# Attention value product: high and low probability halves streamed through one wide matmul, plus helpers for the same form elsewhere

A Trainium2 kernel in Tile, reviewed for correctness before it was run.

## The reference

~~~python
import jax, jax.numpy as jnp
from jax import lax
import numpy as np
D_MODEL = 1024
BATCH = 1
SEQ = 128
DEPTH = 2
DEC_BATCH = 1
DEC_SEQ = 1024
PAST_LEN = 256
GRID_W = 64
N_EVEN = (DEPTH + 1) // 2
N_ODD = DEPTH // 2
EPS = 1e-6
H_RET = 4
DK_RET = D_MODEL // 8
DV_RET = 2 * DK_RET
RET_CHUNK = 128
POOL_WINDOWS = (2, 4, 8, 16)
N_POOL_GROUPS = 4
POOL_WIDTH = D_MODEL // 2
POOL_GROUP_DIM = POOL_WIDTH // N_POOL_GROUPS
EVEN_IN = 2 * H_RET * DK_RET + 2 * H_RET * DV_RET + POOL_WIDTH
EVEN_MIX = H_RET * DV_RET + POOL_WIDTH
HEAD_DIM = 128
N_HEADS = D_MODEL // HEAD_DIM
KV_HEADS = 2
Q_BLOCK = 128
ROPE_BASE = 10000.0
ROPE_PAIRS = HEAD_DIM // 4
QKV_OUT = (N_HEADS + 2 * KV_HEADS) * HEAD_DIM
D_FF = -(-8 * D_MODEL // (3 * 256)) * 256
kernel_name = "hybrid_retpool_gqa_diffusion_step"
def rmsnorm(x, gain):
    x32 = x.astype(jnp.float32)
    y = x32 * lax.rsqrt(jnp.mean(x32 * x32, axis=-1, keepdims=True) + EPS)
    return y.astype(x.dtype) * gain
def swiglu(h, w_in, w_out):
    a, b = jnp.split(h @ w_in, 2, axis=-1)
    return (jax.nn.silu(a) * b) @ w_out
def retention_chunked(q, k, v, log_gamma, s0):
    B, T, H, DK = q.shape
    DV = v.shape[-1]
    nc = T // RET_CHUNK
    dt = q.dtype
    n = jnp.arange(RET_CHUNK, dtype=jnp.float32)
    diff = n[:, None] - n[None, :]
    dmask = jnp.where(diff[None] >= 0, jnp.exp(jnp.maximum(diff, 0.0)[None] * log_gamma[:, None, None]), 0.0).astype(dt)
    xi = jnp.exp((n + 1.0)[:, None] * log_gamma[None, :]).astype(dt)
    zeta = jnp.exp((RET_CHUNK - 1.0 - n)[:, None] * log_gamma[None, :]).astype(dt)
    chunk_decay = jnp.exp(RET_CHUNK * log_gamma).astype(dt)
    def to_chunks(a):
        return a.reshape(B, nc, RET_CHUNK, H, a.shape[-1]).transpose(1, 0, 2, 3, 4)
    def step(s, inp):
        qc, kc, vc = inp
        scores = jnp.einsum('bnhd,bmhd->bhnm', qc, kc) * dmask[None]
        inner = jnp.einsum('bhnm,bmhe->bnhe', scores, vc)
        cross = jnp.einsum('bnhd,bhde->bnhe', qc * xi[None, :, :, None], s)
        s_new = s * chunk_decay[None, :, None, None] + jnp.einsum('bmhd,bmhe->bhde', kc * zeta[None, :, :, None], vc)
        return s_new, inner + cross
    s_fin, out = lax.scan(step, s0.astype(dt), (to_chunks(q), to_chunks(k), to_chunks(v)))
    out = out.transpose(1, 0, 2, 3, 4).reshape(B, T, H, DV)
    return out, s_fin
def multiscale_pool(u, pool_w, pool_scale):
    B, T, _ = u.shape
    ug = u.reshape(B, T, N_POOL_GROUPS, POOL_GROUP_DIM)
    csum = jnp.cumsum(ug.astype(jnp.float32), axis=1)
    P = jnp.concatenate([jnp.zeros((B, 1, N_POOL_GROUPS, POOL_GROUP_DIM), jnp.float32), csum], axis=1)
    half = jnp.array([w // 2 for w in POOL_WINDOWS], jnp.int32)
    t = jnp.arange(T, dtype=jnp.int32)
    lo = jnp.clip(t[:, None] - half[None, :], 0, T)
    hi = jnp.clip(t[:, None] + half[None, :], 0, T)
    gidx = jnp.arange(N_POOL_GROUPS, dtype=jnp.int32)[None, :]
    cnt = (hi - lo).astype(jnp.float32)[None, :, :, None]
    mean = (P[:, hi, gidx, :] - P[:, lo, gidx, :]) / cnt
    d = mean.astype(u.dtype) - ug
    out = jnp.einsum('btgc,gcd->btgd', d, pool_w).reshape(B, T, POOL_WIDTH)
    return out * pool_scale
def ret_pool_mixer(h, w_in, decay_logit, gn_gain, pool_w, pool_scale, w_out, s0_f, s0_b):
    B, T, _ = h.shape
    proj = h @ w_in
    sizes = np.cumsum([H_RET * DK_RET, H_RET * DK_RET, H_RET * DV_RET, H_RET * DV_RET])
    q, k, v, g, u = jnp.split(proj, [int(s) for s in sizes], axis=-1)
    q = q.reshape(B, T, H_RET, DK_RET) * (DK_RET ** -0.5)
    k = k.reshape(B, T, H_RET, DK_RET)
    v = v.reshape(B, T, H_RET, DV_RET)
    lg = jax.nn.log_sigmoid(decay_logit.astype(jnp.float32))
    o_f, s_f = retention_chunked(q, k, v, lg[0], s0_f)
    o_b, s_b = retention_chunked(q[:, ::-1], k[:, ::-1], v[:, ::-1], lg[1], s0_b)
    y = (o_f + o_b[:, ::-1]).astype(jnp.float32)
    mu = jnp.mean(y, axis=-1, keepdims=True)
    var = jnp.mean(jnp.square(y - mu), axis=-1, keepdims=True)
    y = ((y - mu) * lax.rsqrt(var + EPS)).astype(h.dtype).reshape(B, T, H_RET * DV_RET) * gn_gain
    ret_out = jax.nn.silu(g) * y
    pool_out = multiscale_pool(u, pool_w, pool_scale)
    out = jnp.concatenate([ret_out, pool_out], axis=-1) @ w_out
    return out, s_f, s_b
def axial_rope(x):
    T = x.shape[1]
    rows = T // GRID_W
    r = jnp.repeat(jnp.arange(rows, dtype=jnp.float32), GRID_W)
    cl = jnp.tile(jnp.arange(GRID_W, dtype=jnp.float32), rows)
    freqs = ROPE_BASE ** (-jnp.arange(ROPE_PAIRS, dtype=jnp.float32) / ROPE_PAIRS)
    def rot(xh, pos):
        ang = pos[:, None] * freqs[None, :]
        cos = jnp.cos(ang).astype(x.dtype)[None, :, None, :]
        sin = jnp.sin(ang).astype(x.dtype)[None, :, None, :]
        x1, x2 = xh[..., :ROPE_PAIRS], xh[..., ROPE_PAIRS:]
        return jnp.concatenate([x1 * cos - x2 * sin, x2 * cos + x1 * sin], axis=-1)
    hd2 = HEAD_DIM // 2
    return jnp.concatenate([rot(x[..., :hd2], r), rot(x[..., hd2:], cl)], axis=-1)
def block_attention(q, k, v):
    B, S, _, D = q.shape
    G = N_HEADS // KV_HEADS
    nb = S // Q_BLOCK
    qb = q.reshape(B, nb, Q_BLOCK, KV_HEADS, G, D).transpose(1, 0, 2, 3, 4, 5)
    scale = HEAD_DIM ** -0.5
    def one_block(qblk):
        s = jnp.einsum('bqkgd,btkd->bkgqt', qblk, k).astype(jnp.float32) * scale
        p = jax.nn.softmax(s, axis=-1).astype(v.dtype)
        return jnp.einsum('bkgqt,btkd->bqkgd', p, v)
    out = lax.map(one_block, qb)
    return out.transpose(1, 0, 2, 3, 4, 5).reshape(B, S, N_HEADS * D)
def attn_project(h, w_qkv, q_gain, k_gain):
    B, T, _ = h.shape
    q, k, v = jnp.split(h @ w_qkv, [N_HEADS * HEAD_DIM, (N_HEADS + KV_HEADS) * HEAD_DIM], axis=-1)
    q = rmsnorm(q.reshape(B, T, N_HEADS, HEAD_DIM), q_gain)
    k = rmsnorm(k.reshape(B, T, KV_HEADS, HEAD_DIM), k_gain)
    v = v.reshape(B, T, KV_HEADS, HEAD_DIM)
    return q, k, v
def setup_inputs(seed: int = 0) -> dict:
    key = jax.random.key(seed)
    ks = jax.random.split(key, 24)
    nrm = lambda k, shape, s: jax.random.normal(k, shape, jnp.float32) * s
    base_gamma = 1.0 - 2.0 ** (-5.0 - jnp.arange(H_RET, dtype=jnp.float32))
    base_logit = jnp.log(base_gamma / (1.0 - base_gamma))
    return {
        "x_prompt": nrm(ks[0], (BATCH, SEQ, D_MODEL), 1.0),
        "x_sample": nrm(ks[1], (DEC_BATCH, DEC_SEQ, D_MODEL), 1.0),
        "state_ret": nrm(ks[2], (DEC_BATCH, N_EVEN, 2, H_RET, DK_RET, DV_RET), 0.5),
        "cache_k": nrm(ks[3], (DEC_BATCH, N_ODD, PAST_LEN, KV_HEADS, HEAD_DIM), 1.0),
        "cache_v": nrm(ks[4], (DEC_BATCH, N_ODD, PAST_LEN, KV_HEADS, HEAD_DIM), 1.0),
        "c": nrm(ks[5], (DEC_BATCH, D_MODEL), 1.0),
        "c_ctx": nrm(ks[6], (D_MODEL,), 1.0),
        "w_ada": nrm(ks[7], (DEPTH, D_MODEL, 6 * D_MODEL), 0.5 * D_MODEL ** -0.5),
        "b_ada": nrm(ks[8], (DEPTH, 6 * D_MODEL), 0.02),
        "norm_gain": 1.0 + nrm(ks[9], (DEPTH, 4, D_MODEL), 0.05),
        "w_ffn_in": nrm(ks[10], (DEPTH, D_MODEL, 2 * D_FF), D_MODEL ** -0.5),
        "w_ffn_out": nrm(ks[11], (DEPTH, D_FF, D_MODEL), D_FF ** -0.5),
        "w_in_even": nrm(ks[12], (N_EVEN, D_MODEL, EVEN_IN), D_MODEL ** -0.5),
        "ret_decay_logit": base_logit[None, None, :] + nrm(ks[13], (N_EVEN, 2, H_RET), 0.1),
        "ret_gn_gain": 1.0 + nrm(ks[14], (N_EVEN, H_RET * DV_RET), 0.05),
        "pool_w": nrm(ks[15], (N_EVEN, N_POOL_GROUPS, POOL_GROUP_DIM, POOL_GROUP_DIM), POOL_GROUP_DIM ** -0.5),
        "pool_scale": 1.0 + nrm(ks[16], (N_EVEN, POOL_WIDTH), 0.1),
        "w_out_even": nrm(ks[17], (N_EVEN, EVEN_MIX, D_MODEL), EVEN_MIX ** -0.5),
        "w_qkv": nrm(ks[18], (N_ODD, D_MODEL, QKV_OUT), D_MODEL ** -0.5),
        "q_norm_gain": 1.0 + nrm(ks[19], (N_ODD, HEAD_DIM), 0.05),
        "k_norm_gain": 1.0 + nrm(ks[20], (N_ODD, HEAD_DIM), 0.05),
        "w_o": nrm(ks[21], (N_ODD, N_HEADS * HEAD_DIM, D_MODEL), (N_HEADS * HEAD_DIM) ** -0.5),
    }
def reference(x_prompt, x_sample, state_ret, cache_k, cache_v, c, c_ctx, w_ada, b_ada, norm_gain,
              w_ffn_in, w_ffn_out, w_in_even, ret_decay_logit, ret_gn_gain, pool_w, pool_scale,
              w_out_even, w_qkv, q_norm_gain, k_norm_gain, w_o):
    xp, xs = x_prompt, x_sample
    new_ret, new_k, new_v = [], [], []
    for i in range(DEPTH):
        j = i // 2
        mod_p = (jax.nn.silu(c_ctx)[None, :] @ w_ada[i] + b_ada[i])[:, None, :]
        mod_s = (jax.nn.silu(c) @ w_ada[i] + b_ada[i])[:, None, :]
        sh1p, sc1p, g1p, sh2p, sc2p, g2p = jnp.split(mod_p, 6, axis=-1)
        sh1s, sc1s, g1s, sh2s, sc2s, g2s = jnp.split(mod_s, 6, axis=-1)
        hp = rmsnorm(xp, norm_gain[i, 0]) * (1.0 + sc1p) + sh1p
        hs = rmsnorm(xs, norm_gain[i, 0]) * (1.0 + sc1s) + sh1s
        if i % 2 == 0:
            zeros = jnp.zeros((xp.shape[0], H_RET, DK_RET, DV_RET), xp.dtype)
            op, sf, sb = ret_pool_mixer(hp, w_in_even[j], ret_decay_logit[j], ret_gn_gain[j], pool_w[j],
                                        pool_scale[j], w_out_even[j], zeros, zeros)
            new_ret.append(jnp.stack([sf, sb], axis=1))
            os_, _, _ = ret_pool_mixer(hs, w_in_even[j], ret_decay_logit[j], ret_gn_gain[j], pool_w[j],
                                       pool_scale[j], w_out_even[j], state_ret[:, j, 0], state_ret[:, j, 1])
        else:
            qp, kp, vp = attn_project(hp, w_qkv[j], q_norm_gain[j], k_norm_gain[j])
            op = block_attention(qp, kp, vp) @ w_o[j]
            new_k.append(kp)
            new_v.append(vp)
            qs, ksl, vs = attn_project(hs, w_qkv[j], q_norm_gain[j], k_norm_gain[j])
            qs, ksl = axial_rope(qs), axial_rope(ksl)
            k_all = jnp.concatenate([cache_k[:, j], ksl], axis=1)
            v_all = jnp.concatenate([cache_v[:, j], vs], axis=1)
            os_ = block_attention(qs, k_all, v_all) @ w_o[j]
        xp = xp + g1p * rmsnorm(op, norm_gain[i, 1])
        xs = xs + g1s * rmsnorm(os_, norm_gain[i, 1])
        fp = swiglu(rmsnorm(xp, norm_gain[i, 2]) * (1.0 + sc2p) + sh2p, w_ffn_in[i], w_ffn_out[i])
        fs = swiglu(rmsnorm(xs, norm_gain[i, 2]) * (1.0 + sc2s) + sh2s, w_ffn_in[i], w_ffn_out[i])
        xp = xp + g2p * rmsnorm(fp, norm_gain[i, 3])
        xs = xs + g2s * rmsnorm(fs, norm_gain[i, 3])
    new_state_ret = jnp.stack(new_ret, axis=1)
    new_cache_k = jnp.stack(new_k, axis=1)
    new_cache_v = jnp.stack(new_v, axis=1)
    return (xp, xs, new_state_ret, new_cache_k, new_cache_v)
_drawn_inputs = setup_inputs
def setup_inputs(seed=0):
    import zlib
    import numpy as np
    out = dict(_drawn_inputs(seed))
    spreads = {}
    factors = {'state_ret': 8.0, 'ret_gn_gain': 5.157, 'q_norm_gain': 8.0}
    for name, (base, spread) in spreads.items():
        noise = np.random.default_rng([zlib.crc32(name.encode()), seed]).standard_normal(out[name].shape)
        drawn = base * np.exp(spread * noise) if base else spread * noise
        out[name] = __import__('jax').numpy.asarray(drawn.astype(out[name].dtype))
    for name, factor in factors.items():
        out[name] = (out[name] * factor).astype(out[name].dtype)
    return out
~~~

## The kernel before

This version passed the check below.

Parts that the change does not touch are left out, as marked.

~~~python
import math
from contextlib import ExitStack
import numpy as np
import concourse.bass as bass
import concourse.tile as tile
from concourse import mybir
from concourse._compat import with_exitstack
F32 = mybir.dt.float32
F32R = mybir.dt.float32r
ACTF = mybir.ActivationFunctionType
ALU = mybir.AluOpType
AX = mybir.AxisListType
D = 1024
KD = 8
NT = 9
NG = 3
GT = 384
EPS = 1e-6
DFF = 2816
NF = 22
NPRO = 5
NCH = (2, 3, 4, 3, 3, 3, 4)
SCALE = 128.0 ** -0.5
WIN = (2, 4, 8, 16)
UPAD = 1176
C_ID, C_COL, C_RAT, C_SET, C_ROPE = 0, 128, 132, 196, 708
C_ALL = 708 + 2048
def shape_constants():
# ... lines 29 to 33 left out
    i = np.arange(8)
    for g, w in enumerate(WIN):
        h = w // 2
        c[:, C_RAT + 16 * g:C_RAT + 16 * g + 8] = (w / np.minimum(w, i + h)).astype(np.float32)
# ... lines 38 to 43 left out
    for t in range(8):
        tok = np.arange(128) + 128 * t
        for half, pos in enumerate((tok // 64, tok % 64)):
            ang = pos.astype(np.float32)[:, None] * fr[None, :]
            co, si = np.cos(ang), np.sin(ang)
# ... lines 49 to 55 left out
def hybrid_step_kernel(ctx: ExitStack, tc: tile.TileContext, a: dict, outs: list):
# ... lines 57 to 59 left out
    base = ctx.enter_context(tc.tile_pool(name="base", bufs=1))
    psp = ctx.enter_context(tc.tile_pool(name="psp", bufs=1, space=bass.MemoryType.PSUM))
    drp = ctx.enter_context(tc.tile_pool(name="drp", bufs=1, space=bass.MemoryType.DRAM))
    RR = base.tile([128, 26624], F32R, name="RR")
    O = base.tile([128, KD, NT * 128], F32, name="O")
    RAW = base.tile([128, 2, 1024], F32, name="RAW")
    XGT = base.tile([128, 5248], F32, name="XGT")
    XG, T = XGT[:, 0:4096], XGT[:, 4096:5248]
    CT = base.tile([128, 196], F32, name="CT")
    CV = base.tile([128, 64], F32, name="CV")
    modT = base.tile([128, 2, 48, 2], F32, name="modT")
    SC = base.tile([128, 4, KD, 2], F32, name="SC")
    SM = base.tile([128, 64], F32, name="SM")
    PW = base.tile([128, 96 + 16 + 64], F32, name="PW")
    PS = psp.tile([128, 4096], F32, name="PS")
    pool1, pool2 = {}, {}
    def open_mid1(dt):
        if pool1:
            pool1.pop("cm").__exit__(None, None, None)
        cm = tc.tile_pool(name=f"mid1{dt == F32R}", bufs=1, side="left", reuse_waits="tile")
        pool1["cm"] = cm
        return cm.__enter__().tile([128, 5120], dt, name=f"MID1{dt == F32R}")
    def open_mid2(dt):
        if pool2:
            pool2.pop("cm").__exit__(None, None, None)
        cm = tc.tile_pool(name=f"mid2{dt == F32R}", bufs=1, side="right", reuse_waits="tile")
        pool2["cm"] = cm
        return cm.__enter__().tile([128, 4096], dt, name=f"MID2{dt == F32R}")
    M1 = open_mid1(F32)
    M2 = open_mid2(F32)
    ident = CT[:, C_ID:C_ID + 128]
    nhalf = PW[:, 56:64]
    SV = PW[:, 96:112]
    ones = PW[:, 112:176].rearrange("p (d r) -> p d r", d=2)
    def bank(i, n=1):
        return PS[:, i * 512:(i + n) * 512]
    def h_hi(g):
        return RR[:, g * 6144:g * 6144 + 3072].rearrange("p (k t) -> p k t", k=KD)
    def h_lo(g):
        return RR[:, g * 6144 + 3072:g * 6144 + 6144].rearrange("p (k t) -> p k t", k=KD)
    def h_unit(u):
        b = RR[:, u * 2048:(u + 1) * 2048]
        return b[:, 0:1024], b[:, 1024:2048]
    mid2r = {}
    def w_unit(i):
        if i < 4:
            b = RR[:, 18432 + i * 2048:18432 + (i + 1) * 2048]
        else:
            b = mid2r["t"][:, (i - 4) * 2048:(i - 3) * 2048]
        return b[:, 0:1024], b[:, 1024:2048]
    def w_pair(i):
        b = RR[:, 18432 + i * 2048:18432 + (i + 2) * 2048]
        return (b[:, 0:2048].rearrange("p (k f) -> p k f", k=KD),
                b[:, 2048:4096].rearrange("p (k f) -> p k f", k=KD))
    def tok(t):
        return O[:, :, t * 128:(t + 1) * 128]
    ring = {"raw": 0, "sm": 0, "t": 0, "raws": [RAW[:, 0], RAW[:, 1]]}
    def sm(n=1):
        i = ring["sm"]
        if i + n > 64:
            i = 0
        ring["sm"] = i + n
        return SM[:, i:i + n]
    def raw():
        rs = ring["raws"]
        ring["raw"] += 1
        return rs[ring["raw"] % len(rs)]
    def split(hi, lo, src):
        nc.scalar.copy(hi, src)
        nc.vector.tensor_sub(lo, src, hi)
    def load_unit(src, hl, k=None):
        r = raw()
        hi, lo = hl
        if k:
            nc.sync.dma_start(out=r.rearrange("p (k f) -> p k f", k=k), in_=src)
        else:
            nc.sync.dma_start(out=r, in_=src)
        split(hi, lo, r)
    def load_pair(src, hl):
        hi, lo = hl
        for s in range(2):
            load_unit(src[:, 4 * s:4 * s + 4], (hi[:, 4 * s:4 * s + 4].rearrange("p k f -> p (k f)"),
                                               lo[:, 4 * s:4 * s + 4].rearrange("p k f -> p (k f)")), k=4)
    def mm3(out, items, first=True, last=True):
        n = 3 * len(items)
        c = 0
        for lh, ll, rh, rl in items:
            for x, y in ((lh, rh), (lh, rl), (ll, rh)):
                nc.tensor.matmul(out=out, lhsT=x, rhs=y, start=(first and c == 0), stop=(last and c == n - 1))
                c += 1
    def rstd_of(ss, n, w=1):
        r = sm(w)
        nc.gpsimd.tensor_scalar(r, ss, 1.0 / n, EPS, op0=ALU.mult, op1=ALU.add)
        nc.gpsimd.tensor_tensor(r, r, nhalf[:, 0:w], op=ALU.pow)
        return r
    def ttmp():
        i = ring["t"]
        ring["t"] = (i + 1) % 3
        return T[:, i * 384:(i + 1) * 384]
    x_scr = [[drp.tile([128, D], F32, name=f"x{s}_{t}") for t in range(NT)] for s in range(3)]
    gg_scr = [[drp.tile([128, NT * 128], F32, name=f"gg{l}_{f}") for f in range(NF)] for l in range(2)]
    g_scr = [[[drp.tile([1, D], F32, name=f"g{l}_{s}_{k}") for k in range(2)] for s in range(2)] for l in range(2)]
    def x_in(t):
        return a["x_prompt"][0] if t == 0 else a["x_sample"][0, (t - 1) * 128:t * 128, :]
    def x_out(t):
        return y_prompt[0] if t == 0 else y_sample[0, (t - 1) * 128:t * 128, :]
    XB = [XG[:, 0:1024], XG[:, 1024:2048]]
    GB = [XG[:, 2048:3072], XG[:, 3072:4096]]
    def load_gates(l, s):
        for k in range(2):
            nc.sync.dma_start(out=GB[k], in_=g_scr[l][s][k][0:1, :].broadcast_to([128, D]))
    def chain_steps(t, src, xs, xd, junk, last=False, act=False):
        if last:
            xb = (XB + [RAW[:, 0], RAW[:, 1]])[t % 4]
        else:
            xb = XB[t] if t < 2 else (XB[0], GB[0], XB[1])[(t - 2) % 3]
        nc.sync.dma_start(out=xb, in_=xs)
        ot = tok(t)
        ss = sm()
        if len(src.shape) == 2:
            src = src.rearrange("p (k f) -> p k f", k=KD)
        nc.scalar.activation(junk, src, ACTF.Square, accum_out=ss)
        r = rstd_of(ss, D)
        yield
        g = GB[0 if t == 0 else 1].rearrange("p (k f) -> p k f", k=KD)
        x3 = xb.rearrange("p (k f) -> p k f", k=KD)
        if last:
            n = 2 if t == 8 else 1
            for i in range(n):
                c = slice(i * KD // n, (i + 1) * KD // n)
                nc.vector.scalar_tensor_tensor(ot[:, c], src[:, c], r, g[:, c], op0=ALU.mult, op1=ALU.mult)
                nc.vector.tensor_add(x3[:, c], ot[:, c], x3[:, c])
                nc.sync.dma_start(out=xd.rearrange("t (k f) -> t k f", k=KD)[:, c], in_=x3[:, c])
            return
        nc.vector.scalar_tensor_tensor(ot, src, r, g, op0=ALU.mult, op1=ALU.mult)
        nc.vector.tensor_add(x3, ot, x3)
# ... lines 196 to 208 left out
    def hsteps(g, sub, banks, single=False):
        l, second = divmod(sub, 2)
        shp = 24 if second else 0
        def step(k):
            ps = bank(banks[k % len(banks)])[:, 0:GT]
            for j in range(3):
                nc.tensor.transpose(ps[:, j * 128:(j + 1) * 128], O[:, k, (3 * g + j) * 128:(3 * g + j + 1) * 128], ident)
            tm = T[:, 768:1152] if single else ttmp()
            for kind, c0, c1 in (((0, 0, 128), (1, 128, 384)) if g == 0 else ((1, 0, 384),)):
# ... lines 218 to 220 left out
            nc.vector.tensor_sub(h_lo(g)[:, k], tm, h_hi(g)[:, k])
        later.extend([lambda k=k: step(k) for k in range(KD)])
    def go(n=99):
        for _ in range(min(n, len(later))):
            later.pop(0)()
    def hstage(g, sub, banks):
# ... lines 227 to 239 left out
    def ada_finish(l, i, brow, grow, bk, added=False):
        ps = bank(bk)
        if not added:
            nc.vector.tensor_add(brow, ps, brow)
# ... lines 244 to 250 left out
        for c in range(4):
            nc.tensor.transpose(ps[:, c * 128:(c + 1) * 128], brow[:, c * 128:(c + 1) * 128], ident)
        nc.vector.tensor_copy(
            modT[:, l, 16 * i:16 * i + 16].rearrange("p (j c) kind -> p c j kind", c=4),
# ... lines 255 to 261 left out
        nc.vector.scalar_tensor_tensor(
            SC[:, s], modT[:, l, p:p + 8], 1.0,
            CV[:, 16 + 8 * s:24 + 8 * s].unsqueeze(2).to_broadcast([128, KD, 2]), op0=ALU.add, op1=ALU.mult)
    class Ada:
        def __init__(self, l, i, buf, bk, shared=False):
            self.l, self.i, self.bk, self.n, self.shared = l, i, bk, 0, shared
            self.w, (self.brow, self.grow), self.acc = buf[0:2], buf[2:4], buf[4:6]
        def unit(self):
            l, i, n = self.l, self.i, self.n
            j, kk = divmod(n, 4)
            if kk == 0 and n:
                rs = slice(32 * j - 32, 32 * j)
                for kind in range(2):
                    nc.tensor.matmul(out=bank(self.bk)[rs, :], lhsT=ones[:, kind], rhs=self.acc[kind],
                                     start=(kind == 0), stop=(kind == 1), tile_position=(0, 32 * j - 32))
                if self.shared:
                    nc.vector.tensor_add(self.brow[rs, :], bank(self.bk)[rs, :], self.brow[rs, :])
            if n == 16:
                self.n = 17
# ... lines 281 to 287 left out
            for k in range(2):
                for kind in range(2):
                    sv = SV[:, 8 * kind + 2 * kk + k:8 * kind + 2 * kk + k + 1]
                    if kk == 0 and k == 0:
                        nc.scalar.activation(self.acc[kind], b[:, k], ACTF.Identity, scale=sv)
                    else:
# ... lines 294 to 306 left out
    rows.append((56, a["pool_scale"][0].rearrange("(k p) -> k p", p=128)))
    for n, (r0, src) in enumerate(rows):
        (nc.scalar if n % 2 else nc.gpsimd).dma_start(out=stg[r0:r0 + src.shape[0], :], in_=src)
    nc.scalar.dma_start(out=CT, in_=cst[:, 0:196])
    cl = XG[:, 2816:3072].rearrange("p (k r) -> p k r", k=KD)
    nc.gpsimd.memset(XG[:, 2816:3072], 0.0)
    brow0 = M1[:, 640:1152]
    nc.gpsimd.memset(brow0, 0.0)
    ps = bank(7)
    nc.tensor.transpose(ps[:, 0:128], stg, ident)
    nc.vector.tensor_copy(CV, ps[:, 0:64])
    nc.scalar.activation(SV, CV[:, 0:16], ACTF.Silu)
# ... lines 319 to 321 left out
    def x_tile(t):
        x3 = M2[:, 1024 * (t % 4):1024 * (t % 4) + 1024].rearrange("p (k f) -> p k f", k=KD)
        s2 = sm()
        nc.scalar.activation(tok(t), x3, ACTF.Square, accum_out=s2)
# ... lines 326 to 333 left out
    def ada0_unit(n):
        k, half = divmod(n, 2)
        b = aslots[n % len(aslots)]
        nc.sync.dma_start(out=b, in_=a["w_ada"][0, k * 128:(k + 1) * 128, half * 1024:half * 1024 + 1024]
                          .rearrange("p (j c) -> p j c", j=2))
        for jj in range(2):
            j = 2 * half + jj
            ada_last["mm"] = nc.tensor.matmul(out=bank(2)[32 * j:32 * j + 32, :], lhsT=cl[:, k], rhs=b[:, jj],
                                              start=(k == 0), stop=(k == KD - 1), tile_position=(0, 32 * j))
    hc = head_cols(0)
    for n in range(0, 6):
# ... lines 345 to 379 left out
    nc.vector.scalar_tensor_tensor(lg, t8[2], -2.0, lg, op0=ALU.mult, op1=ALU.add)
    for i, (d, c) in enumerate(((0, 0), (1, 1), (0, 2), (1, 3))):
        nc.vector.tensor_scalar(ex[:, 4 * i:4 * i + 4], lg[:, 4 * d:4 * d + 4], CT[:, C_COL + c:C_COL + c + 1], None, op0=ALU.mult)
    nc.vector.tensor_scalar(ex[:, 16:24], lg, 128.0, None, op0=ALU.mult)
# ... lines 384 to 414 left out
    def weave(n=None, to=None):
        to = woven[2] + n if to is None else to
        while woven[2] < min(to, len(woven[0])):
            woven[0][woven[2]]()
            woven[2] += 1
    pbank = {"n": 0, "banks": [0, 1]}
    def pb():
        pbank["n"] += 1
        return bank(pbank["banks"][pbank["n"] % len(pbank["banks"])])
    def proj_T(slot, evac, gs=range(NG)):
        hi, lo = (x.rearrange("p (k f) -> p k f", k=KD) for x in w_unit(slot))
        for g in gs:
            ps = pb()[:, 0:GT]
            mm3(ps, [(hi[:, k], lo[:, k], h_hi(g)[:, k], h_lo(g)[:, k]) for k in range(KD)])
            evac(g, ps)
            hook()
    def proj_N(wp, evac, before=None):
        hi, lo = wp
        for t in range(NT):
# ... lines 434 to 437 left out
            js = slice(j * 128, (j + 1) * 128)
            mm3(ps, [(h_hi(g)[:, k, js], h_lo(g)[:, k, js], hi[:, k], lo[:, k]) for k in range(KD)])
            evac(t, ps)
            hook()
# ... lines 442 to 448 left out
    ST = M2.rearrange("p (c d e) -> p c d e", c=8, d=2)
# ... lines 450 to 453 left out
    def retention(h):
        qk = qk_of(h)
        T_, U_, SCb, YI, CR = bank(3), bank(4), bank(5), bank(6), bank(7)
        nc.sync.dma_start(out=ST[:, 0, 0], in_=a["state_ret"][0, 0, 0, h])
        nc.sync.dma_start(out=ST[:, 7, 1], in_=a["state_ret"][0, 0, 1, h])
        def k_stage(t):
            kp = T_[:, 0:128]
            nc.tensor.transpose(kp, qk[:, 1, t * 128:(t + 1) * 128], ident)
            kf, kb = kfb[:, t % 2, 0], kfb[:, t % 2, 1]
            if t < 8:
# ... lines 464 to 466 left out
        def u_stage(t):
            c = t - 1
            kf, kb = kfb[:, t % 2, 0], kfb[:, t % 2, 1]
            if t < 8:
                nc.tensor.matmul(out=U_[:, 0:256], lhsT=kf, rhs=vb[:, t], start=True, stop=True)
            if t != 1:
                nc.tensor.matmul(out=U_[:, 256:512], lhsT=kb, rhs=vb[:, t], start=True, stop=True)
            if t == 0:
                nc.vector.tensor_copy(ust, U_)
# ... lines 476 to 480 left out
            if c > 0:
                nc.scalar.copy(ST[:, c - 1, 1], U_[:, 256:512])
        def s_stage(t):
            sp = SCb[:, 0:128]
            nc.tensor.matmul(out=sp, lhsT=qk[:, 1, t * 128:(t + 1) * 128], rhs=qk[:, 0, t * 128:(t + 1) * 128],
                             start=True, stop=True)
            nc.vector.tensor_mul(stb[t % 2], sp, msk[h])
        def y_stage(t):
# ... lines 489 to 491 left out
            if t:
                nc.tensor.matmul(out=CR, lhsT=qk[:, 0, t * 128:(t + 1) * 128], rhs=ST[:, c].rearrange("p d e -> p (d e)"),
                                 start=True, stop=True)
            nc.tensor.matmul(out=yi, lhsT=stb[t % 2], rhs=vb[:, t], start=True, stop=True)
            nc.scalar.copy(y, yi)
            if t:
                nc.vector.scalar_tensor_tensor(y, CR[:, 0:256], xi_f(h), y, op0=ALU.mult, op1=ALU.add)
# ... lines 499 to 507 left out
        def o_stage(t):
            yn = ynb[t % 2]
            tp = T_[:, 0:256]
            for e in range(2):
                nc.tensor.transpose(tp[:, e * 128:(e + 1) * 128], yn[:, e * 128:(e + 1) * 128], ident)
            for e in range(2):
                nc.vector.tensor_scalar(O[:, 2 * h + e, t * 128:(t + 1) * 128], tp[:, e * 128:(e + 1) * 128],
# ... lines 515 to 525 left out
        for t in range(NT + 3):
# ... lines 527 to 530 left out
            if 0 <= t - 1 < NT:
                steps.append(lambda t=t: y_stage(t - 1))
                ypos[t - 1] = len(steps)
        return steps, ypos
    def u_cols(j):
        return w_in[:, :, 3072 + 128 * j:3200 + 128 * j]
    for h in range(4):
        A, B = (0, 2) if h % 2 == 0 else (2, 0)
# ... lines 539 to 542 left out
        def ev_q(g, ps, x, qk=qk):
            nc.scalar.copy(qk[:, x, g * GT:(g + 1) * GT], ps)
        if h == 0:
            hsteps(1, 0, [3, 4, 5, 6])
# ... lines 547 to 671 left out
    PROD = {P1: ("a", 0, 0, 0), P6: ("s", 1, 3, 1), P7: ("s", 2, 4, 2), P5: ("s", 0, 2, 3),
            P2: ("a", 1, 1, 0), P4: ("a", 3, 5, 2), P3: ("s", 3, 6, 3)}
    class FFN:
# ... lines 675 to 714 left out
        def prep(self, s):
# ... lines 716 to 720 left out
            split(*self.slot(s), src)
            if p == P3 and f + 1 < NF:
                self.sums(f + 1)
                if f + 2 < NF:
                    self.load(f + 2, False, range(4))
        def product(self, s):
# ... lines 727 to 732 left out
            for c0, w, o in ((0, 288, 224), (288, 288, 512)):
                ps = PS[:, 1024 * reg + o:1024 * reg + o + w]
                n = 0
                for k in range(4):
                    ks = slice(128 * k, 128 * k + 128)
                    xh, xl = self.xop(x, k, 0, c0, w), self.xop(x, k, 1, c0, w)
                    for u, v in ((wh, xh), (wh, xl), (wl, xh)):
                        nc.tensor.matmul(out=ps, lhsT=u[:, ks], rhs=v, start=first and n == 0, stop=n == 11,
                                         skip_group_check=not first)
                        n += 1
        def after(self, s):
# ... lines 744 to 752 left out
            if p == P1:
                nc.scalar.copy(s1, ps)
            elif p == P6:
                nc.vector.tensor_add(u2, ps, s1)
# ... lines 757 to 770 left out
        def begin(self):
            self.load(0, True, (0, 1))
            self.load(1, True, (0, 1))
            self.prep(0)
            later.extend([lambda k=k, b=b: self.first_half(k, b) for b in range(2) for k in range(KD)])
        def evac_h(self, k, ps, tm, parts):
            l = self.l
# ... lines 778 to 780 left out
        def first_half(self, k, b):
            ts, c0, w = (((0, 1, 2), 0, 384), ((3, 4), 384, 192))[b]
            ps = bank(4 + k % 4)
            for j, t in enumerate(ts):
                nc.tensor.transpose(ps[:, j * 128:(j + 1) * 128], O[:, k, t * 128:(t + 1) * 128], ident)
            tm = ttmp()[:, 0:w]
            self.evac_h(k, ps, tm, ((0, 0, 128), (1, 128, 384)) if b == 0 else ((1, 0, 192),))
# ... lines 788 to 790 left out
        def second_half(self, j, b):
# ... lines 792 to 797 left out
            x12, x22, t1, t2, t3, t4 = bufs
            for n, (k, tm) in enumerate(((j, x12), (j + 4, x22))):
                ps = bank(4 + 2 * (j % 2) + n)
                for i, t in enumerate(ts):
                    nc.tensor.transpose(ps[:, i * 128:(i + 1) * 128], O[:, k, t * 128:(t + 1) * 128], ident)
                self.evac_h(k, ps[:, p0:p0 + w], tm, ((1, 0, w),))
            yield
            op = lambda i, lo: self.xop(i, j, lo, c0, w)
            nc.vector.tensor_sub(t1, x12, op(0, 0))
            nc.scalar.copy(op(6, 0), x22)
            nc.vector.tensor_sub(t1, t1, op(0, 1))
            nc.scalar.copy(op(2, 0), t1)
            nc.vector.tensor_sub(t3, x22, x12)
            nc.scalar.copy(op(4, 0), t3)
            nc.vector.tensor_sub(t2, x22, t1)
            nc.scalar.copy(op(3, 0), t2)
            nc.vector.tensor_sub(t4, op(1, 0), t2)
            nc.vector.tensor_add(t4, t4, op(1, 1))
            nc.scalar.copy(op(5, 0), t4)
            for a0, a1 in ((0, 96), (96, 384)) if (j, b) == (3, 1) else ((0, w),):
                hi, lo = (self.xop(6, j, x, c0 + a0, a1 - a0) for x in range(2))
# ... lines 819 to 821 left out
        def run(self):
# ... lines 823 to 825 left out
            for _ in self.second_half(0, 0):
                pass
            for s in range(len(self.steps)):
                f, p = self.steps[s]
                self.product(s)
# ... lines 831 to 857 left out
                self.prep(s + 3)
                if (f, p) == (NPRO, P1) and l == 0:
                    nc.gpsimd.memset(O[:, 4:6, 0:512], 0.0)
                    bufs = [O[:, 0:2, 0:512], O[:, 2:4, 0:512]] + [O[:, r, 0:512] for r in range(4, 8)]
                    adaq.extend([Ada(1, 0, bufs, 2, True), Ada(1, 1, bufs, 2, True)])
                if f >= NPRO and p in (P7, P5):
                    hook()
                if f == NF - 1:
# ... lines 866 to 870 left out
        def out_slot(self, f):
            M1, M2 = self.M1, mid2r["t"]
            r = lambda o, w: RR[:, o:o + w]
            i = f % 7
            b = M1 if i == 4 else RR[:, (13824, 18432, 4608, 0, 0, 9216, 22784)[i]:]
            w = [b[:, 2304 + 512 * x:2816 + 512 * x] for x in range(3)]
            w.append(M1[:, 4352:4864] if i == 6 else b[:, 3840:4352])
# ... lines 878 to 887 left out
        def out_split(self, f):
            g, w = self.out_raw(f)
            gh, gl, wh, wl = self.out_slot(f)
            for hi, lo, x in ((gh, gl, g), (wh[0], wl[0], w[:, 0:512]), (wh[1], wl[1], w[:, 512:1024])):
                tc.keep_in_program_order(nc.scalar.copy(hi, x))
                tc.keep_in_program_order(nc.vector.tensor_sub(lo, x, hi))
        def output(self):
# ... lines 895 to 904 left out
            def advance():
                for item in list(live):
                    t, g = item
                    if next(g, None) is None and g.gi_frame is None:
                        live.remove(item)
                        if not last_layer and t % 3 == 2:
                            hsteps(t // 3, self.next_sub, (6, 7) if t < 8 else (4, 5), t == 8)
            for ci, nf in enumerate(NCH):
                fs = range(f0, f0 + nf)
                f0 += nf
                todo = list(range(f0, f0 + NCH[ci + 1])) if ci + 1 < len(NCH) else []
                start = 6 if ci == 0 else 3
                every = (18 - start) // len(todo) if todo else 99
                lastc = ci == len(NCH) - 1
                if lastc:
                    load_gates(l, 1)
                    if not last_layer:
                        load_blk(0)
                for t in range(NT):
                    js = slice(t * 128, t * 128 + 128)
                    for half in range(2):
                        ps = bank(nb % 4)
                        items = []
                        for f in fs:
                            gh, gl, wh, wl = self.out_slot(f)
                            items.append((gh[:, js], gl[:, js], wh[half], wl[half]))
                        mm3(ps, items)
                        dst = O[:, 4 * half:4 * half + 4, js]
                        p3 = ps.rearrange("p (k f) -> p k f", k=4)
                        if ci == 0:
                            nc.scalar.copy(dst, p3)
                        else:
                            nc.vector.tensor_add(dst, p3, dst)
                        nb += 1
                        n = 2 * t + half
                        if todo and n >= start and (n - start) % every == 0:
                            f = todo.pop(0)
                            self.out_split(f)
                            if f + 3 < NF:
                                self.out_load(f + 3)
                        if not lastc and ci > 0 and n % 4 == 3:
                            hook()
                        go(2)
                    if lastc:
                        advance()
                        junk = PS[:, 2048:3072].rearrange("p (k f) -> p k f", k=KD)
                        g = chain_steps(t, tok(t), self.xs(t), self.xd(t), junk, last=last_layer, act=True)
                        next(g)
                        live.append((t, g))
            while live:
                advance()
                if not last_layer and live and live[-1][0] == 8:
                    go()
            if not last_layer:
                load_blk(1)
    ffn_w = {}
    units = {}
    for i, k in enumerate((0, 1, 2)):
        units[k] = w_unit(i)
    for i, k in enumerate((3, 4, 5, 6, 7, 11, 10, 9, 8)):
        units[k] = h_unit(i)
    order = [0, 1, 2, 3, 4, 5, 6, 7, 11, 10, 9, 8]
# ... lines 967 to 979 left out
    F = FFN(0, None, lambda t: x_scr[0][t], lambda t: x_scr[1][t], 2)
# ... lines 981 to 994 left out
    GQ = T[:, 512:768]
    jnk = [T[:, 256 + 128 * i:384 + 128 * i] for i in range(2)]
    VH = M2[:, 0:2048].rearrange("p (t e) -> p t e", t=8)
    VL = M2[:, 2048:4096].rearrange("p (t e) -> p t e", t=8)
    KR = M1.rearrange("p (v x s) -> p v x s", v=2, x=2)
# ... lines 1000 to 1005 left out
    def qr_buf(bi, t, n):
        q, r = qnb[n % 3], rab[n % 2]
        if bi == 5 and t > 3:
            q, r = RAW[:, 0, 256 * (n % 3):256 * (n % 3) + 256], RAW[:, 1, 512 * (n % 2):512 * (n % 2) + 512]
        return q, r[:, 0:256], r[:, 256:512]
    def qkv_step(bi, t):
# ... lines 1012 to 1014 left out
        js = slice(j * 128, (j + 1) * 128)
        ps = bank(cnt["n"] % 4 if bi < 5 else 3 if t % 2 else 7)[:, 0:256]
        cnt["n"] += 1
        mm3(ps, [(h_hi(g)[:, k, js], h_lo(g)[:, k, js], hi[:, k], lo[:, k]) for k in range(KD)])
        if len(pend) > 1:
            pend.pop(0)()
        if kind == "v":
            if t == 0:
                nc.scalar.copy(vctx, ps)
                nc.gpsimd.dma_start(out=new_cv[0, 0].rearrange("t v d -> t (v d)"), in_=vctx)
            else:
# ... lines 1026 to 1049 left out
        def tail(qn=qn, kind=kind, t=t, n=n_qn):
            tp = bank(6 + n % 2 if NT * bi + t < 4 * NT + 6 else 6)[:, 0:256]
            for e in range(2):
                nc.tensor.transpose(tp[:, e * 128:(e + 1) * 128], qn[:, e * 128:(e + 1) * 128], ident)
            tp3 = tp.rearrange("p (h s) -> p h s", h=2)
            if kind == "k":
                if t == 0:
                    nc.scalar.copy(kctx, tp)
                else:
                    cs = slice(256 + (t - 1) * 128, 256 + t * 128)
                    split(KR[:, :, 0, cs], KR[:, :, 1, cs], tp3)
            else:
                nc.scalar.copy(O[:, 2 * kind:2 * kind + 2, t * 128:(t + 1) * 128], tp3)
        pend.append(tail)
    CVH = RR[:, 18432:18432 + 512].rearrange("p (t e) -> p t e", t=2)
    CVL = RR[:, 18432 + 512:18432 + 1024].rearrange("p (t e) -> p t e", t=2)
    qsb = [(RR[:, 20480 + 512 * i:20736 + 512 * i].rearrange("p (h s) -> p h s", h=2),
            RR[:, 20736 + 512 * i:20992 + 512 * i].rearrange("p (h s) -> p h s", h=2)) for i in range(2)]
    def cached_k():
        r = raw()[:, 0:512]
        nc.sync.dma_start(out=r.rearrange("p (t e) -> p t e", t=2),
                          in_=a["cache_k"][0, 0].rearrange("(t p) v d -> p t (v d)", p=128))
        for t in range(2):
            tp = bank(4)[:, 256 * t:256 * t + 256]
            for e in range(2):
                nc.tensor.transpose(tp[:, e * 128:(e + 1) * 128], r[:, 256 * t + e * 128:256 * t + (e + 1) * 128], ident)
            cs = slice(t * 128, (t + 1) * 128)
            split(KR[:, :, 0, cs], KR[:, :, 1, cs], tp.rearrange("p (h s) -> p h s", h=2))
    def cached_v():
        r = raw()[:, 0:512].rearrange("p (t e) -> p t e", t=2)
        nc.sync.dma_start(out=r, in_=a["cache_v"][0, 0].rearrange("(t p) v d -> p t (v d)", p=128))
        split(CVH, CVL, r)
    def ctx_pair(hp):
        v = hp // 2
        sp = bank(4)[:, 0:256]
        for e in range(2):
            nc.tensor.matmul(out=sp[:, e * 128:(e + 1) * 128], lhsT=O[:, 2 * hp + e, 0:128], rhs=kctx[:, v * 128:(v + 1) * 128],
                             start=True, stop=True)
        nm, su, rs = sm(2), sm(2), sm(2)
# ... lines 1089 to 1096 left out
        def fin():
            tp = bank(4)[:, 256:512]
            for e in range(2):
                nc.tensor.transpose(tp[:, e * 128:(e + 1) * 128], pp[:, e * 128:(e + 1) * 128], ident)
            nc.scalar.copy(pp, tp)
        def fin2():
            op = bank(5)[:, 0:256]
            nc.tensor.matmul(out=op, lhsT=vctx[:, v * 128:(v + 1) * 128], rhs=pp, start=True, stop=True)
            nc.scalar.copy(O[:, 2 * hp:2 * hp + 2, 0:128], op.rearrange("p (i s) -> p i s", i=2))
        return fin, fin2
    units = {}
    for i, k in enumerate((0, 1)):
        units[k] = w_unit(2 + i)
    for i, k in enumerate((2, 3, 4, 5, 6, 7)):
        units[k] = h_unit(3 + i)
    P = [XGT[:, 1280 * i:1280 * (i + 1)] for i in (0, 2, 1, 3)]
    pairs = [(t, hp) for t in range(1, NT) for hp in range(4)]
    st = {"u": 0}
    smx = {}
    def q_split(n):
        t, hp = pairs[n]
        qh, ql = qsb[n % 2]
        src = O[:, 2 * hp:2 * hp + 2, t * 128:(t + 1) * 128]
        nc.gpsimd.tensor_copy(qh, src)
        nc.gpsimd.tensor_sub(ql, src, qh)
    def scores(n, e):
        v = pairs[n][1] // 2
        qh, ql = qsb[n % 2]
        for c0, w in (((0, 512), (512, 512), (1024, 256)) if e == 0 else ((0, 256), (256, 512), (768, 512))):
            mm3(PS[:, 1280 * e + c0:1280 * e + c0 + w],
                [(qh[:, e], ql[:, e], KR[:, v, 0, c0:c0 + w], KR[:, v, 1, c0:c0 + w])])
        sp = PS[:, 1280 * e:1280 * e + 1280]
        mx, nm, su, rs = sm(), sm(), sm(), sm()
        nc.vector.reduce_max(nm, sp, axis=AX.X, negate=True)
        p = P[(2 * n + e) % 4]
        st['act'] = nc.scalar.activation(p, sp, ACTF.Exp, bias=nm, scale=1.0, accum_out=su)
        nc.vector.reciprocal(rs, su)
        if e == 1:
            nc.vector.tensor_scalar(p, p, rs, None, op0=ALU.mult)
        else:
            nc.scalar.activation(p, p, ACTF.Identity, scale=rs)
        smx[n, e] = p
    pts = {}
    def p_trans(n, u):
        tp = bank(5 + u % 2)
        for jj in range(2):
            for e in range(2):
                c = (2 * jj + e) * 128
                j = 2 * u + jj
                nc.tensor.transpose(tp[:, c:c + 128], smx[n, e][:, j * 128:(j + 1) * 128], ident)
        b = RR[:, 1024 * (st["u"] % 6):1024 * (st["u"] % 6) + 1024]
        st["u"] += 1
        split(b[:, 0:512], b[:, 512:1024], tp)
        pts[n, u] = b
    def values(n, u):
        t, hp = pairs[n]
        v = hp // 2
        op = bank(7)[:, 0:256]
        b = pts.pop((n, u))
        ph, pl = b[:, 0:512], b[:, 512:1024]
        for jj in range(2):
            j = 2 * u + jj
            vs = slice(v * 128, (v + 1) * 128)
            lh, ll = (CVH[:, j, vs], CVL[:, j, vs]) if j < 2 else (VH[:, j - 2, vs], VL[:, j - 2, vs])
            mm3(op, [(lh, ll, ph[:, jj * 256:jj * 256 + 256], pl[:, jj * 256:jj * 256 + 256])], j == 0, j == 9)
        if u == 4:
            nc.scalar.copy(O[:, 2 * hp:2 * hp + 2, t * 128:(t + 1) * 128], op.rearrange("p (h s) -> p h s", h=2))
    for g in range(NG):
        for bi in range(2):
            for t in range(3 * g, 3 * g + 3):
                qkv_step(bi, t)
                go(2 if g else 0)
        if g:
            go()
    load_blk(2)
    load_blk(3)
    side = {(3, 2): cached_k, (5, 1): cached_v}
    ctx_at = [(4, 0), (4, 3), (4, 6), (5, 2)]
    cf = []
    for bi in range(2, 6):
        for t in range(NT):
            qkv_step(bi, t)
            if cf and cf[0][0] <= NT * bi + t:
                cf.pop(0)[1]()
            if bi == 5 and t == 5:
                q_split(0)
            if bi == 5 and t in (6, 7):
                scores(0, t - 6)
            if (bi, t) in side:
                side[bi, t]()
            if (bi, t) in ctx_at:
                fa, fb = ctx_pair(ctx_at.index((bi, t)))
                cf += [(NT * bi + t + 2, fa), (NT * bi + t + 3, fb)]
        if bi + 2 < len(blocks):
            load_blk(bi + 2)
    for f in pend:
        f()
    q_split(1)
    for n in range(len(pairs)):
        if n + 2 < len(pairs):
            q_split(n + 2)
        for w in 'T0 v3 S0 T1 v4 T2 S1 T3 V0 V1 T4 V2'.split():
            c, u = w[0], int(w[1])
            if c == 'S' and n + 1 < len(pairs):
                scores(n + 1, u)
            elif c == 'T':
                p_trans(n, u)
            elif c == 'V':
                values(n, u)
            elif c == 'v' and n:
                values(n - 1, u)
        if n % 2 == 1 and 6 <= n // 2 < 14:
            k = n // 2 - 6
            r = raw()
            nc.sync.dma_start(out=r, in_=a["w_o"][0, k * 128:(k + 1) * 128, :])
            with tc.issue_after(st["act"].ins if hasattr(st["act"], "ins") else st["act"]):
                nc.scalar.copy(units[k][0], r)
            nc.vector.tensor_sub(units[k][1], r, units[k][0])
    values(len(pairs) - 1, 3)
    values(len(pairs) - 1, 4)
    load_gates(1, 0)
    F = FFN(1, M1, lambda t: x_scr[2][t], x_out, None)
# ... lines 1219 to 1224 left out
_INS = ["x_prompt", "x_sample", "state_ret", "cache_k", "cache_v", "c", "c_ctx", "w_ada", "b_ada", "norm_gain",
        "w_ffn_in", "w_ffn_out", "w_in_even", "ret_decay_logit", "ret_gn_gain", "pool_w", "pool_scale",
        "w_out_even", "w_qkv", "q_norm_gain", "k_norm_gain", "w_o"]
_OUTS = [(1, 128, 1024), (1, 1024, 1024), (1, 1, 2, 4, 128, 256), (1, 1, 128, 2, 128), (1, 1, 128, 2, 128)]
def kernel(**inputs):
# ... lines 1230 to 1233 left out
    for name in _INS + ["consts"]:
        arr = shape_constants() if name == "consts" else np.ascontiguousarray(inputs[name])
        arrays[f"in_{name}_dram"] = arr
        aps[name] = nc.dram_tensor(f"in_{name}_dram", arr.shape, mybir.dt.from_np(arr.dtype), kind="ExternalInput").ap()
    outs = []
    for i, shape in enumerate(_OUTS):
        outs.append(nc.dram_tensor(f"out_{i}_dram", shape, F32, kind="ExternalOutput").ap())
    with tile.TileContext(nc) as tc:
        hybrid_step_kernel(tc, aps, outs)
    r = _run(nc, [arrays], core_ids=[0])
    return tuple(r.results[0][f"out_{i}_dram"] for i in range(len(_OUTS)))
~~~

## The change

Each key block's value product was three 256-column matmuls: V-high with P-high, V-high with P-low, and V-low with P-high. The change streams P-high and P-low together as one 512-column moving operand against V-high, leaving V-low times P-high as a single 256-column matmul, so each block takes two matmuls instead of three. The two column halves of bank 7 collect separate partial sums over the ten blocks. A ScalarE copy and a VectorE add then join them into `O`. `w_wide` and `mm_wide` provide the same form for weight products.

~~~diff
--- before.py
+++ after.py
@@ -110,8 +110,10 @@
     def w_pair(i):
         b = RR[:, 18432 + i * 2048:18432 + (i + 2) * 2048]
         return (b[:, 0:2048].rearrange("p (k f) -> p k f", k=KD),
                 b[:, 2048:4096].rearrange("p (k f) -> p k f", k=KD))
+    def w_wide(i):
+        return RR[:, 18432 + i * 2048:18432 + (i + 2) * 2048].rearrange("p (x k f) -> p k x f", x=2, k=KD)
     def tok(t):
         return O[:, :, t * 128:(t + 1) * 128]
     ring = {"raw": 0, "sm": 0, "t": 0, "raws": [RAW[:, 0], RAW[:, 1]]}
     def sm(n=1):
@@ -146,8 +148,14 @@
         for lh, ll, rh, rl in items:
             for x, y in ((lh, rh), (lh, rl), (ll, rh)):
                 nc.tensor.matmul(out=out, lhsT=x, rhs=y, start=(first and c == 0), stop=(last and c == n - 1))
                 c += 1
+    def mm_wide(out, items):
+        n = len(items)
+        for i, (lh, ll, rw, rh) in enumerate(items):
+            two_ = [(lh, rw, out.rearrange("p (x f) -> p x f", x=2)), (ll, rh, out[:, 0:256])]
+            for c, (x, y, o) in enumerate(two_ if i == 0 else two_[::-1]):
+                nc.tensor.matmul(out=o, lhsT=x, rhs=y, start=(i == 0 and c == 0), stop=(i == n - 1 and c == 1))
     def rstd_of(ss, n, w=1):
         r = sm(w)
         nc.gpsimd.tensor_scalar(r, ss, 1.0 / n, EPS, op0=ALU.mult, op1=ALU.add)
         nc.gpsimd.tensor_tensor(r, r, nhalf[:, 0:w], op=ALU.pow)
@@ -1150,18 +1158,22 @@
         pts[n, u] = b
     def values(n, u):
         t, hp = pairs[n]
         v = hp // 2
-        op = bank(7)[:, 0:256]
+        op = bank(7)
         b = pts.pop((n, u))
-        ph, pl = b[:, 0:512], b[:, 512:1024]
+        pw = b.rearrange("p (x j f) -> p j x f", x=2, j=2)
         for jj in range(2):
             j = 2 * u + jj
             vs = slice(v * 128, (v + 1) * 128)
             lh, ll = (CVH[:, j, vs], CVL[:, j, vs]) if j < 2 else (VH[:, j - 2, vs], VL[:, j - 2, vs])
-            mm3(op, [(lh, ll, ph[:, jj * 256:jj * 256 + 256], pl[:, jj * 256:jj * 256 + 256])], j == 0, j == 9)
+            two_ = [(lh, pw[:, jj], op.rearrange("p (x f) -> p x f", x=2)), (ll, pw[:, jj, 0], op[:, 0:256])]
+            for i, (x, y, o) in enumerate(two_[::-1] if j == 9 else two_):
+                nc.tensor.matmul(out=o, lhsT=x, rhs=y, start=(j == 0 and i == 0), stop=(j == 9 and i == 1))
         if u == 4:
-            nc.scalar.copy(O[:, 2 * hp:2 * hp + 2, t * 128:(t + 1) * 128], op.rearrange("p (h s) -> p h s", h=2))
+            ov = O[:, 2 * hp:2 * hp + 2, t * 128:(t + 1) * 128]
+            nc.scalar.copy(ov, op[:, 256:512].rearrange("p (h s) -> p h s", h=2))
+            nc.vector.tensor_add(ov, op[:, 0:256].rearrange("p (h s) -> p h s", h=2), ov)
     for g in range(NG):
         for bi in range(2):
             for t in range(3 * g, 3 * g + 3):
                 qkv_step(bi, t)
~~~

## The check

The check is the build for the chip, then a run in the instruction-level simulator with its race detector on. The run must end, and the outputs must be finite and agree with the reference within bounds. The ways it can end:

A. it passes
B. a data race: two accesses to the same memory (SBUF, PSUM or DRAM) that nothing orders, a PSUM bank conflict among them
C. a semaphore race: a wait that different increments can meet, or an increment or clear that is not ordered with a wait and can change what the wait sees
D. deadlock or hang: instructions wait on each other for ever, whether the build finds the cycle, the simulator stops, or the run times out
E. NaN or inf turns up in an output or on the way
F. wrong values: finite, but they differ from the reference by more than the check allows
G. a read of memory that was never written or still holds another tile's data, or an access out of bounds
H. the build refuses the kernel: no space, an operand or instruction that the hardware rules do not allow, or a check of the builder such as low-precision accumulation
I. the chip stops the program with an error

## The review, before the run

Only `values` changes behaviour. `w_wide` and `mm_wide` are defined, but no hunk calls them and no existing line can, so they emit no instructions.

**Operand layout.** `p_trans` puts block jj, head e at column `(2 * jj + e) * 128`. `split` writes high to `b[:, 0:512]` and low to `b[:, 512:1024]`. `b.rearrange("p (x j f) -> p j x f", x=2, j=2)` gives f=256, with x stepping 512 and j stepping 256.
- `pw[:, jj]` is high columns jj·256..+256, then the low columns of the same block.
- `pw[:, jj, 0]` equals the old `ph[:, jj * 256:jj * 256 + 256]`.
- The output is viewed as `p x f` with the same 2×256 shape.
- All steps stay inside the partition.

**Arithmetic.** Columns 0:256 sum Vh·Ph + Vl·Ph, and columns 256:512 sum Vh·Pl. Their sum is the three products `mm3` formed. Only the rounding order moves.

**Size.** 512 fp32 columns are exactly one bank. `output` and `scores` already issue 512-column products through `mm3`.

**Accumulation bits.** Start is set only at j=0, i=0, which is the wide matmul over all 512 columns. It clears and sets the whole bank, as the Trainium skill's PSUM page describes for a zero region. The narrow matmul that follows adds onto set bits in 0:256. Blocks 1 to 8 run wide then narrow without start. At j=9 the order reverses, so stop lands on the wide matmul and closes every column that start opened. No column is read unwritten or left open.

**Group spread over calls.** For pair n the loop issues V0, V1, V2, then `v3` and `v4` in the next trip, before that trip's V0. So j runs 0..9 without another pair's group between. The last pair is finished by `values(len(pairs) - 1, 3)` and `values(len(pairs) - 1, 4)`.

**Who else uses bank 7.** The new use of columns 256:512 needs this.
- `scores` covers `1280 * e` to `1280 * e + 1280`, so columns 0..2559, banks 0 to 4.
- `p_trans` uses `bank(5 + u % 2)`, banks 5 and 6.
- `qkv_step` and its tails touch bank 7 earlier, and all pending tails run before the loop.
- Nothing else in the loop reaches columns 3584..4095.

**Evacuation.** ScalarE reads 256:512 and writes `ov`. VectorE reads 0:256 and `ov`, then writes `ov`. The read of `ov` orders the add after the copy, so the two engines do not read bank 7 together, which the PSUM page counts as a collision. The next pair's start matmul must wait for both readers, and Tile's dependency tracking on `PS` supplies that. The add has one PSUM input and one SBUF input, the same form as `nc.vector.tensor_add(dst, p3, dst)`.

**Reuse of `O`.** `ov` overwrites pair n's q slot. `q_split(n)` ran earlier, and `scores` reads its copy in `qsb`. Other `q_split` calls touch other pairs' slices. The later output projection depends on the add as the last writer.

**Reuse of the P ring.** There are six slots of 1024 in `RR`. The wide matmul reads both halves of a slot, as the old three did, and with the same issue order. A strided read overlaps both writers, so the waits remain. No new tile or slot is taken, so no slot deadlock can arise.

**Least trust.** The narrow matmul inside a group that was opened over the whole bank deserves the least trust. A check that keyed groups by the exact output pattern might refuse `op[:, 0:256]`. Tracking by zero region or by address accepts it, and the reversal at j=9 suits both. The 3-D fp32r moving operand is second: two free dims with unit inner step fit the skill's SBUF page on operand patterns.

Chances: A 91%, B 1.5%, C 0.5%, D 1%, E 0.5%, F 2%, G 0.5%, H 2.5%, I 0.5%.

Forecast: A

## The result

The version passed the check. It also gave the right result on a Trainium2 chip.

## Which parts matter

Each of these was run through the same check:

- the change without its part at lines 114 to 114 (from `def tok(t):`) of the kernel before: passed the check
- the change without its part at lines 150 to 150 (from `def rstd_of(ss, n, w=1):`) of the kernel before: passed the check

## Why

The two runs with a helper left out settle that part. The kernel passed without `w_wide` and, separately, without `mm_wide`. Nothing shown calls either, so the behaviour rests on `values` alone.

**Opening the group.** Start is `start=(j == 0 and i == 0)`. At j=0 the list is in plain order, so the start falls on the 512-column matmul. It opens both halves of bank 7, and the narrow matmul that follows adds into columns 0:256. A start on both matmuls of j=0 would have broken it. The narrow one would overwrite block 0's V-high·P-high and clear the bits of 256:512, so block 1 would overwrite block 0's V-high·P-low. That slip was not run.

**Closing the group.** `two_[::-1] if j == 9 else two_` puts the stop on the wide matmul, so the closing matmul covers every column that was opened. A stop on the narrow one was not run.

**One group at a time.** The trip order is `'T0 v3 S0 T1 v4 T2 S1 T3 V0 V1 T4 V2'`. Blocks u=3 and u=4 of pair n-1 come before V0 of pair n. The last pair gets its two calls after the loop. So j runs 0 to 9 with no other pair's start in between.

**The newly used half of bank 7.** The old `values` used columns 0:256 only. In the main loop, `scores` ends at column 2560 (banks 0 to 4) and `p_trans` uses `bank(5 + u % 2)`. Any loop user of bank 7's upper half could have had its data overwritten by the wide matmuls; the old start already cleared the written-bits of the whole bank. Earlier users, such as `qkv_step` and its tails, come before the loop in code order.

**Operand view.** A P slot holds high in 0:512 and low in 512:1024, each with two 256-column blocks. `"p (x j f) -> p j x f"` gives block jj as its 256 high columns, then its 256 low columns. That matches the output view `"p (x f) -> p x f"`. Swapping x and j in the source pattern would pair high columns of both blocks with one V block: finite, wrong sums. This was not run.

**Joining the halves.** ScalarE copies 256:512 into `ov`, then VectorE adds 0:256 and `ov` into `ov`. The add reads what the copy wrote, and this orders the two engines. Two engines reading one bank × quadrant together would be a collision; Tile also serialises same-bank accesses within one tensor such as `PS`. A two-operand VectorE add of both halves would take two PSUM inputs, of which trn2 reads the second as zeros with no error. The next pair's start overwrites bank 7, so it must follow both reads. The dependencies tracked on `PS` order it.

**Slot reuse.** The P ring has six slots. The most live at once is four: after T3 of a trip, blocks 0 to 3 of the current pair. The order of the `p_trans` and `values` calls is unchanged. Overwriting `ov` is safe for q, because `q_split` and `scores` for that pair come earlier in the code.

**Not settled.** No run isolates the start/stop order, the operand view or the two-step join. The account of each rests on reading the code and on the pass as a whole. The size of the numerical difference from the reference is not shown, nor is any gain in speed.

## On a chip

A simulator pass alone leaves open whether real PSUM bits follow the same rule when a narrow matmul adds into part of a group opened over the whole bank. The order of the ScalarE and VectorE reads of bank 7 is within what the check covers, since a PSUM bank conflict counts as a data race there. A skill page says wrong bits give wrong numbers with no error; here the version also gave the right result on a Trainium2 chip, which closes the question for the inputs of that run only.

## The review in hindsight

The forecast was right. The deciding step was the accumulation count: "Start is set only at j=0, i=0, which is the wide matmul over all 512 columns", together with the trace of V0 to `v4` across trips, which shows one open group at a time. The search for other users of columns 3584..4095 closed the other serious risk, since the upper half of that bank had not been used by `values` before.

The claim that the helpers emit nothing was confirmed by the two runs that left each out.

One step was thinner than it could be. The P ring was passed with "the same issue order" instead of a count. The count is short: at most four of the six slots are live, after T3. The risk named as least trusted, a narrow output inside a wider group, did not come true.

## What to carry to other kernels

When several matmuls of different widths share one accumulation group, check that the group has one start, on the first matmul issued, because a start clears the written-bits of the whole bank in the quadrants it writes; here that matmul also covers every column of the group. When a product grows into columns it left alone before, list every other user of that bank while the group is open. When two PSUM halves are joined, check that each VectorE instruction has at most one PSUM tensor input and that a data dependency or other ordering keeps two engines from reading the bank together.
